# A change to a kernel

A Trainium2 kernel in raw Bass. Each change is traced through the code before it is run; then its result is given, and at the end why.

## The inputs

From the reference program:

~~~python
D_MODEL = 1024
BATCH = 1
SEQ = 512
DEPTH = 1
DEC_BATCH = 8
DEC_SEQ = 4
PAST_LEN = 256
PAGE_SIZE = 128
HEAD_DIM = 64
H_A = 4
DSA_PAIRS = ((128, 1), (512, 4), (2048, 16))
H_B_GROUP = 2
H_B = H_B_GROUP * len(DSA_PAIRS)
H_C = 6
W_A = H_A * HEAD_DIM
W_B = H_B * HEAD_DIM
W_C = H_C * HEAD_DIM
N_BRANCH = 3
MLSTM_CHUNK = 64
FORGET_BIAS = 3.0
MOBA_BLOCK = 256
MOBA_TOPK = 3
MOBA_QCHUNK = 64
REL_BUCKETS = 32
REL_MAX_DIST = 2048
D_FF = ((8 * D_MODEL + 3 * 256 - 1) // (3 * 256)) * 256
SPLIT_SIZES = (W_A, W_A, W_A, W_A, H_A, H_A, W_B, W_B, W_B, W_C, W_C, W_C, N_BRANCH * D_MODEL)
N_IN = sum(SPLIT_SIZES)
SPLIT_IDX = [int(i) for i in np.cumsum(SPLIT_SIZES)[:-1]]
EPS = 1e-6
kernel_name = 'hybrid_mlstm_dilated_moba_decoder_step'
~~~

The reference program's inputs, by name, type and shape:

~~~text
x_prompt: float32 [1, 512, 1024]
x_sample: float32 [8, 4, 1024]
state_mlstm_C: float32 [1, 8, 4, 64, 64]
state_mlstm_n: float32 [1, 8, 4, 64]
state_mlstm_m: float32 [1, 8, 4]
cache_dsa_kv1: float32 [1, 8, 128, 2, 2, 64]
cache_dsa_kv2: float32 [1, 8, 256, 2, 2, 64]
cache_dsa_kv3: float32 [1, 8, 256, 2, 2, 64]
cache_moba_k: float32 [1, 20, 128, 6, 64]
cache_moba_v: float32 [1, 20, 128, 6, 64]
page_table: int32 [8, 2]
norm_mix: float32 [1, 1024]
w_in: float32 [1, 1024, 6408]
b_if: float32 [1, 8]
mlstm_gain: float32 [1, 256]
rel_bias: float32 [32, 12]
w_br_a: float32 [1, 256, 1024]
w_br_b: float32 [1, 384, 1024]
w_br_c: float32 [1, 384, 1024]
w_out: float32 [1, 1024, 1024]
norm_ffn: float32 [1, 1024]
w_gate_up: float32 [1, 1024, 5632]
w_down: float32 [1, 2816, 1024]
norm_final: float32 [1024]
~~~

## The kernel

This version passes the check below. Parts that the changes do not touch are left out, as marked.

~~~python
from contextlib import ExitStack
import numpy as np
import concourse.bass as bass
from concourse import mybir
ALU = mybir.AluOpType
ACT = mybir.ActivationFunctionType
AXX = mybir.AxisListType.X
F32 = mybir.dt.float32
F32R = mybir.dt.float32r
P = 128
D = 1024
KD = D // P
TP, NB, TB = 512, 8, 4
TS = NB * TB
T = TP + TS
HALF = (256, T - 256)
NT = TP // P
HD = 64
HA = 4
D_FF = 2816
# ... lines 21 to 43 left out
def bias_masks():
    dist = TP - 1 - np.arange(REV)
    out = np.zeros((HEADS, REV), np.float32)
    for head in range(HEADS):
        kind, ok = kind_of(head), dist >= 0
# ... lines 49 to 79 left out
class Steps:
    def __init__(self, eng, sem):
        self.eng, self.sem, self.n = eng, sem, 0
    def do(self, ins):
        ins.then_inc(self.sem, 1)
        self.n += 1
        return self.n
    def sync(self):
        self.eng.wait_ge(self.sem, self.n)
    def then(self, ins):
        self.do(ins)
        self.sync()
# ... lines 92 to 101 left out
def build(nc, I, O, X):
    with ExitStack() as ctx:
# ... lines 104 to 106 left out
        ctx.enter_context(nc.sbuf_tensor("whole", [P, (top - low) // 4 - 16], F32))
        sems = {}
        def sem(name):
            if name not in sems:
                sems[name] = ctx.enter_context(nc.semaphore(name))
            return sems[name]
        class Map:
# ... lines 114 to 116 left out
            def __call__(self, name, shape, dt=F32):
                n = 4 * int(np.prod(shape[1:]))
                assert self.at + n <= self.end, (name, self.at, n, self.end)
                t = nc.alloc_sbuf_tensor_at(name, shape, dt, offset=self.at)
                self.at += n + (-n % 64)
                return t
        keep = Map(low)
        con = keep("con", [P, C_W])
        ident = con[:, C_ID:C_ID + P]
# ... lines 126 to 131 stand in the diff
        rstd = keep("rstd", [P, T])
        ssq = keep("ssq", [P, T])
        xT = keep("xT", [P, KD, T])
        h_at = keep.at
        h_hi = keep("h_hi", [P, KD, T], F32R)
        h_lo = keep("h_lo", [P, KD, T], F32R)
# ... lines 138 to 227 left out
        ring = [Map(a_v)("ring0", [P, 16, P]), Map(a_v + 8192)("ring1", [P, 16, P]),
                Map(a_v + 16384)("ring2", [P, 16, P]), Map(a_s)("ring3", [P, 16, P])]
# ... lines 230 to 245 left out
        TH = T // 2
        h7_hi = Map(h_at)("h7_hi", [P, KD // 2, 7, TH], F32R)
        ga = Map(h_at + 4 * (KD // 2) * 7 * TH)("ga", [P, 2, T])
# ... lines 249 to 253 left out
        sv = m("sv", [P, 8, TH])
        xs2 = m("xs2", [P, 2, TH])
        s7_lo = m("s7_lo", [P, 3, 7, TH], F32R)
        u2p5 = m("u2p5", [P, 2, TH])
        sg = sq
        o_st = Map(region)("o_st", [P, NT + 1, D])
        rt = Map(region + 4 * (NT + 1) * D)("rt", [P, 8])
        acc = ctx.enter_context(nc.psum_tensor("acc", [P, 8, 512], F32))
        def two(ap, half):
            return ap[:, HALF[0] * half:HALF[0] + HALF[1] * half]
        w_in, w_gu, w_dn, w_out = I["w_in"][0], I["w_gate_up"][0], I["w_down"][0], I["w_out"][0]
# ... lines 265 to 289 left out
        n_merge = len(blocks)
        for j in range(0, KD, 2):
            add_load([(0, 0, rows(w_out, 0, KD, j * P, 256))], KD)
        n_wout = len(blocks)
        n_all = n_wout
        ffn_load = len(loads)
        KPS = (2, 3, 3, 3)
        FIRST = (0, 2, 5, 8)
        pairs = []
# ... lines 299 to 305 left out
        NPAIR = len(pairs)
        for kind, c, j in pairs:
            if kind == "down":
                k0 = 2 * FIRST[c]
# ... lines 310 to 312 left out
        def depth(n):
            return KPS[pairs[n][1]] if pairs[n][0] == "down" else KD // 2
# ... lines 315 to 324 left out
        stream += [(NPAIR - 1, 4), (NPAIR - 1, 3)]
        pos = {np_: i for i, np_ in enumerate(stream)}
        RING, LEAD = 6, 5
        B_SLOT = {1: 0, 3: 1, 2: 2, 5: 3, 6: 4, 7: 5, 4: 6}
        def tm(i):
            return n_wout + 0.25 * i
# ... lines 331 to 337 stand in the diff
        mm_at = [0]
        holder, before = {}, {}
        n_sum = 0
        sum_at = {}
        def allot(w):
            nonlocal n_sum
            bank = n_sum % 6 if w >= n_proj + 12 else n_sum % 4 if w < 3 else n_sum % 2
# ... lines 345 to 360 left out
        mm_done, acc_ev, w_hi_done, w_lo_done = sem("mm_done"), sem("acc_ev"), sem("w_hi_done"), sem("w_lo_done")
        OLD = [(n_sum + t) % 6 for t in range(6)]
        BANK = ({"a": 6, "e": 7, "b": OLD[0], "c": OLD[1]}, {"a": OLD[2], "b": OLD[3], "c": OLD[4], "e": OLD[5]})
        RT = OLD[0]
# ... lines 365 to 375 left out
        ffn_ev, seeded, ffn_n2 = sem("ffn_ev"), sem("seeded"), sem("ffn_n2")
# ... lines 377 to 379 left out
        def place(p):
            return {2: "a", 4: "c", 7: "e", 3: "e"}[p]
        def bank(n, name):
            return acc[:, BANK[n % 2][name], 0:TH]
        def w_part(n, m, k):
            load = ffn_load + n
            v = raw[:, load % 3, 0:2 * depth(n) * 256].rearrange("p (k h n) -> p h k n", h=2, n=256)
            return v[:, k, :, P * m:P * (m + 1)]
# ... lines 388 to 396 stand in the diff
                t = (wx_lo if low else wx_hi)[:, slot, :]
            else:
                at = (n_wout - 2 + slot // 2 - 1) % 2
                t = (w_lo if low else w_hi)[:, at, 512 * (slot % 2):512 * (slot % 2 + 1)]
            return t[:, 0:depth(n) * P].rearrange("p (k n) -> p k n", n=P)
        def slot_free(eng, i):
            if i >= RING:
                eng.wait_ge(mm_done, products_done + i - RING + 1)
            elif i >= 2:
                eng.wait_ge(mm_done, mm_at[n_wout - 2 + i // 2])
            else:
                eng.wait_ge(mm_done, mm_at[n_merge])
        def w_ready(eng, n):
            load = ffn_load + n
            eng.wait_ge(w_loaded[load % 3], loaded_count[load])
        def lag(n, t):
            return tm(pos[n, 3] + (1 + t / 20 if n + 1 < NPAIR and follows(n + 1) else t))
        N_TOK = {1: slice(TH, T), 2: slice(0, TH)}
        s_tile = sv[:, 0:4, :].rearrange("p (m h) n -> p m (h n)", m=2)
        N_FINE = 7
        T_SIG, T_GATE, T_SUMS, T_BHI, T_BLO = 1.8, 2.6, 2.2, 3.4, 4.2
        lo_of_h = {s: 3 + i for i, s in enumerate((0, 3, 4, 2, 5, 6, 1))}
        def b_ready(q, slot):
            return q + 1 if q < 3 else lo_of_h[slot] + 1 if q == 3 else 3 + N_FINE + 2 * (q - 4) + (1 if slot < 4 else 2)
        def raw_block(w):
            load, kts, ncol, off = blocks[w]
            v = raw[:, load % 3, 0:kts * ncol].rearrange("p (k n) -> p k n", n=ncol)
# ... lines 424 to 429 stand in the diff
                sp.wait_ge(w_lo_done, n_wout + pos[n - 3 - ffn_load, 3] + 1)
            elif n >= 3:
                sp.wait_ge(w_lo_done, last_block[n - 3] + 1)
            for k0, c0, src in parts:
# ... lines 434 to 439 stand in the diff
            if w >= 2:
                act.wait_ge(mm_done, mm_at[w - 1])
            c = HD if w == 0 else P
            nc.scalar.activation(split_block(w_hi, w)[:, :, 0:c], raw_block(w)[:, :, 0:c], ACT.Copy).then_inc(w_hi_done, 1)
        def split_lo(dve, w):
            dve.wait_ge(w_hi_done, w + 1)
            if w == 0:
                both = split_block(w_hi, w)
                nc.vector.tensor_tensor(both[:, :, HD:P], raw_block(w)[:, :, 0:HD], both[:, :, 0:HD].bitcast(F32),
                                        ALU.subtract).then_inc(w_lo_done, 1)
                return
            nc.vector.tensor_tensor(split_block(w_lo, w), raw_block(w), split_block(w_hi, w).bitcast(F32),
                                    ALU.subtract).then_inc(w_lo_done, 1)
# ... lines 453 to 470 left out
        def summed(w, n):
            idx, bank = groups[w][n][0:2]
# ... lines 473 to 504 left out
        def store_tok(pool, t):
# ... lines 506 to 509 left out
            done = k_stored[k_stores.index(t) % 2] if s == 0 else sem("v_stored")
            if name[1] == "b":
                lw = min((128, 512, 2048)[i], TP)
                order = "(i p) s h d -> p i s (h d)" if i == 0 else "(p i) s h d -> p i s (h d)"
                dst = o_pkv[i][0, 0].rearrange(order, p=P)[:, :, s, :]
                pool.dma_start(dst, prompt[:, NT - lw // P:NT, :]).then_inc(done, 16)
                n = LW[i]
                dst = o_skv[i][0, :, n - TB:n, s].rearrange("b t h d -> b t (h d)")
                pool.dma_start(dst, sample).then_inc(done, 16)
            else:
                o_p, o_s = ((o_pk, o_sk), (o_pv, o_sv))[s]
                dst = o_p[0, 0].rearrange("(i p) h d -> p i (h d)", p=P)[:, :, P * i:P * (i + 1)]
                pool.dma_start(dst, prompt).then_inc(done, 16)
                dst = o_s[0].rearrange("b t h d -> (b t) (h d)")[:, P * i:P * (i + 1)]
# ... lines 524 to 532 left out
        for u, (i, heads) in enumerate(units):
            off, mine = 0, []
            for h in heads:
                k0 = 0
# ... lines 537 to 573 left out
        for n, (_, q) in enumerate(ring_order):
# ... lines 575 to 598 left out
        with nc.Block() as blk:
# ... lines 600 to 682 left out
            def _(pool):
# ... lines 684 to 718 left out
                def factors():
# ... lines 720 to 722 left out
                    for s in range(2):
                        at = 2 * 2 * NT * P * s
# ... lines 725 to 779 left out
                    pool.dma_start(S4[r0:r0 + TS, q, 2 * P - w:2 * P + TB], src).then_inc(sem("mask_in"), 16)
                pool.wait_ge(sem("qk4"), len(k_steps))
                set_to(Ppad[:, :, :, :], 0.0, "ppad")
                for k in range(KD):
                    for c in (1, 2):
# ... lines 785 to 809 stand in the diff
                        kind, c, j = pairs[n]
                        if kind == "gate":
                            yield lag(n, T_GATE)
                            for m in range(2):
                                pool.wait_ge(sem("sg_done"), 2 * j + m + 1)
                                nc.gpsimd.tensor_tensor(ga[:, m, :], ga[:, m, :], sg[:, m, :], ALU.mult).then_inc(sem("t_done"), 1)
# ... lines 816 to 823 left out
            def _(pe):
                def rstd_rows():
# ... lines 826 to 829 left out
                    for i in range(NT + 1):
# ... lines 831 to 833 left out
                        nc.tensor.matmul(out, ones[0:n, :], diag[0:n, i, 0:n], start=True, stop=True).then_inc(sem("rstd_mm"), 1)
# ... lines 835 to 997 left out
                def scores(n):
                    u, i, h, k0, off = segs[n]
# ... lines 1000 to 1007 left out
                def turn_p(n):
                    u, i, h, k0, off = segs[n]
# ... lines 1010 to 1018 left out
                def outputs(n):
                    u, i, h, k0, off = segs[n]
# ... lines 1021 to 1041 left out
                def sample():
# ... lines 1043 to 1049 left out
                    def turn_k(n):
# ... lines 1051 to 1054 left out
                        tiles, done, count = ring_tiles("k", q)
# ... lines 1056 to 1065 left out
                    for n, (m, batches) in enumerate(k_steps):
# ... lines 1067 to 1074 left out
                        for i, b in enumerate(batches):
                            for c in range(2):
                                ins = nc.tensor.matmul(scores4(q)[:, 2 * P - w:2 * P], Qpad[:, m % 2, b, :], KTs[n % 2][:, c, w * i:w * (i + 1)],
                                                       start=b == 0 and c == 0, stop=b == NB - 1 and c == 1, skip_group_check=True)
                        ins.then_inc(sem("qk4"), 1)
                def second_norm():
                    yield tm(2)
# ... lines 1082 to 1087 stand in the diff
                        nc.tensor.matmul(bank(n, name), h7_hi[:, 0, 0, 0:P], h7_hi[:, 0, 0, :], start=True, stop=True)
                def product(i):
                    n, p = stream[i]
                    kind, c, j = pairs[n]
                    hi, lo, slot = w_slot(i, False), w_slot(i, True), B_SLOT[p]
                    b_his, b_los, q0 = (s7_hi, s7_lo, 4 + FIRST[c]) if kind == "down" else (h7_hi, h7_lo, 0)
                    name = {1: "a", 2: "a", 5: "e", 3: "e", 6: "b", 7: "c", 4: "c"}[p]
                    pe.wait_ge(w_lo_done, n_wout + i + 1)
                    if p == 1 and n >= 2:
                        pe.wait_ge(ffn_ev, evacs[n - 2, 2])
                    if p == 5 and n >= 2:
                        pe.wait_ge(ffn_ev, evacs[n - 2, 3])
                    if p in (6, 7):
                        pe.wait_ge(seeded, seeds[n, "b" if p == 6 else "c"])
                    if p == 4:
                        pe.wait_ge(ffn_ev, evacs[n, 7])
# ... lines 1104 to 1112 left out
                def sample_outputs():
# ... lines 1114 to 1124 left out
                    for j, (q, c) in enumerate(pv):
                        tiles, done, count = ring_tiles("v", q)
# ... lines 1127 to 1186 left out
                for w in range(n_all):
                    pe.wait_ge(w_lo_done, w + 1)
# ... lines 1189 to 1194 left out
                pe.wait_ge(b_lo, 2 * KD + 1)
                for i, (n, p) in enumerate(stream):
                    side.until(tm(i))
                    if i == 0:
                        pe.wait_ge(acc_ev, n_sum - 4)
# ... lines 1200 to 1206 stand in the diff
                    return P if i < NT else TS
                def y_turned(i, ks):
                    n = out_rows(i)
                    for k in ks:
                        ins = nc.tensor.transpose(acc[0:n, y_bank(i) + k // 4, P * (k % 4):P * (k % 4 + 1)],
                                                  xT[:, k, P * i:P * i + n], ident)
                    return ins
                pe.wait_ge(ffn_ev, evacs[NPAIR - 2, 3])
                pe.wait_ge(sem("ssq_done"), KD + KD - 1)
                for i in range(NT + 1):
                    n = out_rows(i)
                    nc.tensor.matmul(acc[0:n, RT, i:i + 1], ssq[:, P * i:P * i + n], ones[:, 0:1], start=i == 0, stop=False,
                                     skip_group_check=True)
                pe.wait_ge(sem("xg_done"), KD - 1)
                y_turned(0, range(4))
                pe.wait_ge(sem("sq_done"), KD + KD)
# ... lines 1223 to 1226 left out
                ins.then_inc(sem("rt_mm"), 1)
# ... lines 1228 to 1237 left out
            def _(act):
# ... lines 1239 to 1245 left out
                    nc.scalar.activation(ssx[:, :], ssx[:, :], ACT.Sqrt, bias=eps[:, :], scale=1.0 / D).then_inc(sem("std_done"), 1)
# ... lines 1247 to 1273 left out
                def mlstm():
# ... lines 1275 to 1290 left out
                    for u in range(HA * NT):
# ... lines 1292 to 1302 left out
                        bias = by_tok[:, HA * i + h:HA * i + h + 1]
# ... lines 1304 to 1309 left out
                    for h in range(HA):
                        ins = nc.scalar.activation(W[0:TS, 1, TS * h:TS * (h + 1)], W[0:TS, 1, TS * h:TS * (h + 1)], ACT.Exp,
                                                   bias=by_tok[0:TS, 32 + h:33 + h])
# ... lines 1313 to 1380 left out
                def turned(n):
                    u, i, h, k0, off = segs[n]
# ... lines 1383 to 1402 left out
                def gates():
                    for w in range(n_proj, n_merge):
                        if info[w][0] == "gate":
                            _, j, r = info[w]
# ... lines 1407 to 1436 left out
                def merge():
# ... lines 1438 to 1450 left out
                    for k in range(KD):
# ... lines 1452 to 1455 left out
                        nc.scalar.activation(s_tile[:, k % 2, :], xT[:, k, :], ACT.Copy, scale=vecs[:, 8 + k:9 + k]).then_inc(sem("hs_done"), 1)
                        if k >= 2:
                            act.wait_ge(sem("ssq_done"), k - 1)
                        nc.scalar.activation(sq[:, k % 2, :], xT[:, k, :], ACT.Square).then_inc(sem("sq_done"), 1)
                def b_his(q, slots, hi):
                    nc.scalar.copy(hi[:, slots, :], sv[:, 1 + slots.start:1 + slots.stop, :]).then_inc(b_hi, 1)
                def h_parts():
                    for q in range(3):
                        yield n_merge + 2 * q + 2.5
                        act.wait_ge(sem("b_sum"), 4 * q + 4)
                        b_his(q, slice(0, 7), h7_hi[:, q])
                    yield n_wout - 0.55
                    act.wait_ge(sem("hs_done"), KD - 1)
                    b_his(3, slice(0, 1), h7_hi[:, 3])
                    act.wait_ge(sem("b_sum"), 13)
                    b_his(3, slice(3, 4), h7_hi[:, 3])
                    yield n_wout + 0.04
                    act.wait_ge(sem("b_sum"), 14)
                    b_his(3, slice(4, 5), h7_hi[:, 3])
                    act.wait_ge(sem("hs_done"), KD)
                    b_his(3, slice(1, 3), h7_hi[:, 3])
                    act.wait_ge(sem("b_sum"), 16)
                    b_his(3, slice(5, 7), h7_hi[:, 3])
                def w_highs():
                    for i in range(len(stream)):
                        n, p = stream[i]
# ... lines 1482 to 1489 stand in the diff
                        yield tm(i + 1)
                        act.wait_ge(mm_done, products_done + i + 1)
                        if what == "b":
                            src, dst = bank(n, "a"), bank(n, "b")
                        elif what == "c":
                            if n >= 2:
                                act.wait_ge(ffn_ev, evacs[n - 2, 4])
                            src, dst = bank(n, "b"), bank(n, "c")
                        elif what == "u2":
                            if n >= 1:
                                act.wait_ge(ffn_ev, evacs[n - 1, 3])
                            src, dst = bank(n, "b"), u2p5[:, 0, :]
                        else:
                            if n >= 1:
                                act.wait_ge(ffn_ev, evacs[n - 1, 7])
                            src, dst = bank(n, "e"), u2p5[:, 1, :]
                        nc.scalar.copy(dst, src).then_inc(seeded, 1)
                def gating():
                    for n, (kind, c, j) in enumerate(pairs):
                        if kind == "gate":
                            yield lag(n, T_SIG)
                            act.wait_ge(ffn_ev, evacs[n, 3])
                            act.wait_ge(ffn_n2, n + 1)
                            if j >= 1:
                                act.wait_ge(sem("t_done"), 2 * j)
                            else:
                                act.wait_ge(sem("ssq_done"), KD)
                            for m in range(2):
                                nc.scalar.activation(sg[:, m, :], ga[:, m, :], ACT.Sigmoid).then_inc(sem("sg_done"), 1)
                        if kind == "up":
                            for part, count in ((slice(0, 4), 16 + 4 * j + 1), (slice(4, 7), 16 + 4 * j + 4)):
                                yield lag(n, T_BHI + part.start / 4)
                                act.wait_ge(sem("b_sum"), count)
                                b_his(4 + j, part, s7_hi[:, j - FIRST[c]])
                def feed():
# ... lines 1525 to 1531 stand in the diff
                        yield tm(pos[n, 3] + 1.3)
                        if k == 0:
                            nc.scalar.activation(spare[:, :], one[:, :], ACT.Sqrt)
                        act.wait_ge(ffn_ev, evacs[n, 3])
                        act.wait_ge(ffn_n2, n + 1)
                        if k >= 2:
                            act.wait_ge(sem("ssq_done"), KD + k - 1)
                        nc.scalar.activation(sq[:, k % 2, :], xT[:, k, :], ACT.Square).then_inc(sem("sq_done"), 1)
                        nc.scalar.activation(xT[:, k, :], xT[:, k, :], ACT.Copy, scale=vecs[:, 16 + k:17 + k]).then_inc(sem("xg_done"), 1)
# ... lines 1541 to 1544 left out
                def x_hi(half):
                    for k in range(KD):
                        act.wait_ge(sem("x_tr"), 4 * half + k // 2 + 1)
                        nc.scalar.activation(h_hi[:, k, HB * half:HB * (half + 1)], x_bank(k, half), ACT.Copy,
                                             scale=vecs[:, k:k + 1]).then_inc(sem("h_hi_done"), 1)
# ... lines 1550 to 1563 left out
                nc.scalar.copy(xT[:, :, TP:T], acc[:, 7, 0:KD * TS].rearrange("p (k n) -> p k n", n=TS)).then_inc(sem("xs_ev"), 1)
                squares(1), squares(2)
                x_hi(1)
                side = Side(rstd_rows(), turn(), mlstm(), dilated(), attention(), gates(), sample(), sample_low(), sample_softmax(), merge(), h_parts(),
                            bank_seeds(), w_highs(), gating(), feed())
                for w in range(n_all):
                    side.until(w + 0.05)
# ... lines 1571 to 1582 stand in the diff
                    nc.scalar.activation(o_st[0:n, i, 0:512], acc[0:n, y_bank(i), :], ACT.Copy, scale=rt[0:n, i:i + 1]).then_inc(sem("y_left"), 1)
            @blk.vector
            def _(dve):
                v = Steps(dve, sem("dve_step"))
                def evac(w, half):
                    if w < n_proj:
                        name, i = kinds[w]
                        idx, src, ready = summed(w, half)
                        dve.wait_ge(mm_done, ready)
# ... lines 1592 to 1600 left out
                        if name[0] == "v":
# ... lines 1602 to 1604 left out
                            dst = v_st[:, n % 2, :]
                        elif name == "oa":
                            dst = oaT[:, i, :]
                        else:
                            dst = (qT if name[0] == "q" else kT)[:, Q0[name[1]] + i, :]
# ... lines 1610 to 1617 left out
                        if far(name, i):
# ... lines 1619 to 1621 left out
                            dst = strided(dst[:, 0:TP])[:, n // NT * half:n // NT * (half + 1), :]
# ... lines 1623 to 1626 left out
                    elif w < n_merge and info[w][0] == "gate":
                        _, j, r = info[w]
# ... lines 1629 to 1638 left out
                    elif w < n_merge:
                        k = info[w][1]
                        g, n = gs[(k // 2) % 2], k % 2
                        for c in ((0,) if half == 0 else (1, 2)):
# ... lines 1643 to 1647 left out
                            for hf in range(2):
                                idx, src, ready = summed(w, 2 * c + hf)
                                dve.wait_ge(mm_done, ready)
                                nc.vector.scalar_tensor_tensor(two(gated_part(k, c), hf), two(g[:, 2 * c + n, :], hf), 1.0, src,
                                                               ALU.add, ALU.mult).then_inc(acc_ev, 1)
                            dve.wait_ge(acc_ev, summed(w, 2 * c + 1)[0] + 1)
                            nc.vector.nop().then_inc(sem("gated"), 1)
                    elif w < n_wout:
                        k = w - n_merge
                        idx, src, ready = summed(w, half)
                        dve.wait_ge(mm_done, ready)
                        nc.vector.tensor_tensor(two(xT[:, k, :], half), src, two(xT[:, k, :], half), ALU.add).then_inc(acc_ev, 1)
                        if half == 1:
                            add_squares(k, 0)
                def add_squares(k, base):
                    dve.wait_ge(sem("sq_done"), base + k + 1)
                    if k == 0:
                        nc.vector.tensor_copy(ssq[:, :], sq[:, 0, :]).then_inc(sem("ssq_done"), 1)
                    else:
# ... lines 1667 to 1673 stand in the diff
                def h_parts():
# ... lines 1675 to 1693 stand in the diff
                    dve.wait_ge(b_hi, 2 * KD + 5)
                    b_low(slice(3, 4), hi, lo)
                    yield n_wout + 0.01
                    dve.wait_ge(sem("hs_done"), KD)
                    dve.wait_ge(sem("b_sum"), 13)
# ... lines 1699 to 1705 stand in the diff
                    b_low(slice(2, 3), hi, lo)
                    dve.wait_ge(b_hi, 2 * KD + 8)
                    b_low(slice(5, 6), hi, lo)
                    yield n_wout + 0.5
                    b_low(slice(6, 7), hi, lo)
                    b_low(slice(1, 2), hi, lo)
                def w_lows():
                    for i in range(len(stream)):
                        n, p = stream[i]
                        yield tm(i - LEAD) + 0.01 if i >= 4 else n_wout - 0.9 + 0.05 * i
                        dve.wait_ge(w_hi_done, n_wout + i + 1)
                        nc.vector.tensor_tensor(w_slot(i, True), w_source(n, p), w_slot(i, False).bitcast(F32),
                                                ALU.subtract).then_inc(w_lo_done, 1)
# ... lines 1719 to 1725 stand in the diff
                        kind, c, j = pairs[n]
# ... lines 1727 to 1749 stand in the diff
                        dve.wait_ge(ffn_ev, evacs[n, 3])
# ... lines 1751 to 1774 stand in the diff
                                b_low(part, s7_hi[:, j - FIRST[c]], s7_lo[:, j - FIRST[c]])
                        if n >= NPAIR - KD // 2:
                            for k in (2 * j, 2 * j + 1):
                                if k < KD - 1:
                                    yield tm(pos[n, 3] + 2.2 + 0.6 * (k % 2))
                                    add_squares(k, KD)
                def merge():
                    for i, n in enumerate(Y_PART):
                        yield T_SA + T_P + len(pv) * D_PV + (0.12, 0.12, 0.2, 0.2, 0.21, 0.4, 0.5, 0.6, 0.9)[i]
                        dve.wait_ge(sem("y_hi_done"), i + 1)
                        nc.vector.tensor_tensor(y_part(y_lo, n), y_made(n), y_part(y_hi, n).bitcast(F32),
                                                ALU.subtract).then_inc(sem("y_lo_done"), 1)
                    for w in range(n_proj, n_merge):
                        if info[w][0] == "br":
# ... lines 1789 to 1791 left out
                            nc.vector.scalar_tensor_tensor(mg_lo[:, k, :], mt[:, 0, :], 0.5, mg_hi[:, k, :].bitcast(F32),
                                                           ALU.mult, ALU.subtract).then_inc(sem("mg_lo_done"), 1)
                def rstd_rows():
                    yield 0.5
                    dve.wait_ge(sem("std_done"), 1)
# ... lines 1797 to 1808 left out
                def mlstm():
# ... lines 1810 to 1893 left out
                    for h in range(HA):
                        p = par(h)
                        at = QpA[p:p + HD, h // 2, 0, 0:1]
# ... lines 1897 to 2027 left out
                def biased(u):
# ... lines 2029 to 2038 left out
                    c0 = P * (NT - 1 - i + k0)
# ... lines 2040 to 2051 left out
                def collect(n):
                    _, i, h, k0, off = segs[n]
# ... lines 2054 to 2089 left out
                def queries():
                    for m, q in enumerate(Q_ORDER):
# ... lines 2092 to 2096 left out
                        parts = []
                        for h in range(2):
                            p = HD * h
                            for c in (0, HD):
                                at = Qpad[p:p + HD, m % 2, 0, c + TS * h:c + TS * h + 1]
# ... lines 2102 to 2150 left out
                def sample_collect():
# ... lines 2152 to 2154 left out
                    for j, (q, c) in enumerate(pv):
# ... lines 2156 to 2163 left out
                        at = Ppad[:, j % 2, 0, 0:1]
                        nc.vector.tensor_copy(bass.AP(at.tensor, at.offset, [at.ap[0], [TS, 2], [P + TB, NB], [1, TB]]),
                                              src.rearrange("p (h b t) -> p h b t", h=2, t=TB)).then_inc(sem("pp_done"), 1)
                def sample_back():
                    yield T_SA + T_P + 0.15 + len(pv) * D_PV
                    dve.wait_ge(sem("ob_tr"), 1)
                    for h in range(2):
# ... lines 2171 to 2176 stand in the diff
                        dve.wait_ge(sem("h_hi_done"), KD * half + 2 * (k // 2) + 2)
                        sl = slice(HB * half, HB * (half + 1))
                        nc.vector.scalar_tensor_tensor(h_lo[:, k, sl], x_bank(k, half), vecs[:, k:k + 1],
                                                       h_hi[:, k, sl].bitcast(F32), ALU.mult, ALU.subtract).then_inc(sem("h_lo_done"), 1)
# ... lines 2181 to 2191 left out
                nc.vector.tensor_tensor(h_lo[:, :, TP:T], xg[:, :, :], h_hi[:, :, TP:T].bitcast(F32),
                                        ALU.subtract).then_inc(sem("xs_lo"), 1)
                x_kept(2)
                x_kept(3)
                x_lo(1)
                split_lo(dve, 1)
# ... lines 2198 to 2204 stand in the diff
                        split_lo(dve, w + 1)
                    side.until(w + 0.5)
                    evac(w, 0)
                    side.until(w + 1)
# ... lines 2209 to 2218 stand in the diff
                    nc.vector.tensor_scalar(o_st[0:n, i, 512:D], acc[0:n, y_bank(i) + 1, :], rt[0:n, i:i + 1], None,
                                            ALU.mult).then_inc(sem("y_right"), 1)
    return nc
OUT_SHAPES = [
    (1, TP, D), (NB, TB, D), (1, 1, HA, HD, HD), (1, 1, HA, HD), (1, 1, HA),
# ... lines 2224 to 2232 left out
    arrays.update(con=wide_constants(), rowc=row_constants(), scan=scan_constants(), oh=bias_selectors(), bmask=bias_masks())
# ... lines 2234 to 2245 left out
~~~

## The check

Each version is built for the chip and then run in the instruction-level simulator with its race detector on. The run must end, and the outputs must be finite and agree with the reference within bounds. A version can fail by a data race, a semaphore race, a deadlock, NaN or inf, wrong values, a read of memory that it has not written, or a refusal by the build. The simulator fills memory that was never written with NaN and refuses most reads of bytes that still belong to an earlier tile. The race detector takes semaphore waits and drains, with what follows from them, as order. Queue order serves between TensorE's matmuls and transposes, except in the row-tile case below; on another engine it does not order a compute instruction's write after an earlier compute instruction's read, whatever the distance. It also counts as data races, when nothing orders them, two engines on one PSUM bank and 32-partition quadrant, reads included; two matmuls from different row tiles of one tiling mode into one bank and quadrant; and two Pool instructions in which different Q7 cores both read or both write the same 16 partitions, the cores being counted from each operand's start partition. A wait on an engine's compute instruction covers its earlier compute instructions. Most reads of SBUF or PSUM bytes last written under another tensor's name are refused, padding included.

## Change 1, to the kernel above

~~~diff
--- before.py
+++ after.py
@@ -126,6 +126,7 @@
         rowc = keep("rowc", [HA, R_W])
         vecs = keep("vecs", [P, 26])
         ones = keep("ones", [P, P])
+        rtok = keep("rtok", [P, 16])
         eps = keep("eps", [P, 1])
         one = keep("one", [P, 1])
         spare = keep("spare", [P, 1])
@@ -331,7 +332,7 @@
         w_loaded = [sem(f"w_loaded{i}") for i in range(3)]
         loaded_count, seen = [], [0, 0, 0]
         for n, (parts, _) in enumerate(loads):
-            seen[n % 3] += 16 * len(parts)
+            seen[n % 3] += 16 * (len(parts) + (2 if n >= ffn_load else 0))
             loaded_count.append(seen[n % 3])
         last_block = {b[0]: w for w, b in enumerate(blocks)}
         groups = []
@@ -388,9 +389,12 @@
         def w_sum(n, i):
             return wsum[:, n % 2, i, 0:depth(n) * P].rearrange("p (k n) -> p k n", n=P)
         def w_source(n, p):
-            if p in (1, 2, 4, 7):
-                return w_part(n, *{1: (0, 0), 2: (0, 1), 4: (1, 1), 7: (1, 0)}[p])
-            return w_sum(n, 0 if p == 5 else 1)
+            if p in (5, 6):
+                return w_sum(n, p - 5)
+            return w_part(n, *{1: (0, 0), 2: (0, 1), 3: (0, 1), 4: (1, 1), 7: (1, 0)}[p])
+        in_chain = sorted([(tm(pos[n, 1] - 9), n, 5) for n in range(NPAIR)] + [(tm(pos[n, 1] - 6.5), n, 6) for n in range(NPAIR)]
+                          + [(tm(pos[n, 2] - LEAD + 0.4), n, 3) for n in range(NPAIR)])
+        chain_at = {(n, p): z + 1 for z, (_, n, p) in enumerate(in_chain)}
         def w_slot(i, low):
             slot, (n, p) = i % RING, stream[i]
             if slot < 2:
@@ -424,6 +428,17 @@
             return v[:, :, off:off + P]
         def split_block(t, w):
             return t[:, w % 2, 0:blocks[w][1] * P].rearrange("p (k n) -> p k n", n=P)
+        def first_terms(sp, n):
+            kind, c, j = pairs[n]
+            w, k0, c0 = (w_dn, 2 * FIRST[c], 0) if kind == "down" else (w_gu, 0, D_FF if kind == "up" else 0)
+            if n >= 2:
+                sp.wait_ge(w_lo_done, n_wout + pos[n - 2, 3] + 1)
+            else:
+                sp.wait_ge(mm_done, mm_at[n_merge])
+            for z, m in ((0, 1), (1, 0)):
+                at = c0 + (2 * j + m) * P
+                src = w[k0 * P:(k0 + 2 * depth(n)) * P, at:at + P].rearrange("(k h p) n -> p h k n", h=2, p=P)[:, 0]
+                sp.dma_start(w_sum(n, z), src).then_inc(w_loaded[(ffn_load + n) % 3], 16)
         def load_weights(sp, n):
             parts, ncol = loads[n]
             if n - 3 >= ffn_load:
@@ -434,6 +449,8 @@
                 k, mcol = src.shape[1], src.shape[2]
                 dst = raw[:, n % 3, k0 * ncol:(k0 + k) * ncol].rearrange("p (k n) -> p k n", n=ncol)
                 sp.dma_start(dst[:, :, c0:c0 + mcol], src).then_inc(w_loaded[n % 3], 16)
+            if n >= ffn_load:
+                first_terms(sp, n - ffn_load)
         def split_hi(act, w):
             load = blocks[w][0]
             act.wait_ge(w_loaded[load % 3], loaded_count[load])
@@ -785,25 +802,27 @@
                         pool.wait_ge(sem("gated"), 3 * k + c + 1)
                         st.then(nc.gpsimd.tensor_tensor(mt[:, 0, :], mt[:, 0, :], gated_part(k, c), ALU.add))
                     nc.gpsimd.nop().then_inc(sem("mg_done"), 1)
+                chain, alone = sem("sum_chain"), sem("sum_alone")
+                def add_to(out, in_, done):
+                    pool.dma_start(out, in_, accum_op=ALU.add).then_inc(done, 16)
                 def w_sums():
-                    for n in range(NPAIR):
-                        at = pos[n, 1]
-                        yield tm(at - 5)
-                        pool.wait_ge(mm_done, mm_at[n_merge])
-                        w_ready(pool, n)
-                        if n >= 2:
-                            pool.wait_ge(w_lo_done, n_wout + pos[n - 2, 3] + 1)
-                        done = sem("w_sum")
-                        nc.gpsimd.tensor_tensor(w_sum(n, 0), w_part(n, 1, 0), w_part(n, 1, 1), ALU.add).then_inc(done, 1)
-                        yield tm(at - 4)
-                        pool.wait_ge(done, 4 * n + 1)
-                        nc.gpsimd.tensor_tensor(w_sum(n, 1), w_sum(n, 0), w_part(n, 0, 0), ALU.subtract).then_inc(done, 1)
-                        yield tm(at - 2.5)
-                        nc.gpsimd.tensor_tensor(w_part(n, 1, 0), w_part(n, 0, 0), w_part(n, 1, 0), ALU.subtract).then_inc(done, 1)
-                        yield tm(at - 1)
-                        pool.wait_ge(done, 4 * n + 3)
-                        pool.wait_ge(w_lo_done, n_wout + pos[n, 6] + 1)
-                        nc.gpsimd.tensor_tensor(w_sum(n, 1), w_part(n, 0, 1), w_sum(n, 1), ALU.subtract).then_inc(done, 1)
+                    pool.wait_ge(mm_done, mm_at[n_merge])
+                    for z, (time, n, p) in enumerate(in_chain):
+                        yield time
+                        if p == 5:
+                            w_ready(pool, n)
+                            if n:
+                                pool.wait_ge(alone, 16 * n)
+                            add_to(w_part(n, 1, 0), w_part(n, 0, 0), alone)
+                        if z:
+                            pool.wait_ge(chain, 16 * z)
+                        if p == 5:
+                            add_to(w_sum(n, 0), w_part(n, 1, 1), chain)
+                        elif p == 6:
+                            add_to(w_sum(n, 1), w_sum(n, 0), chain)
+                        else:
+                            pool.wait_ge(w_lo_done, n_wout + pos[n, 2] + 1)
+                            add_to(w_part(n, 0, 1), w_sum(n, 1), chain)
                 def gated_up():
                     g = 0
                     for n in range(NPAIR):
@@ -1082,6 +1101,10 @@
                     pe.wait_ge(sem("ssq_done"), KD)
                     for half in range(2):
                         ins = nc.tensor.matmul(acc[:, OLD[4 + half], 0:HALF[half]], ones[:, :], two(ssq, half), start=True, stop=True)
+                    for i in range(NT + 1):
+                        n = P if i < NT else TS
+                        ins = nc.tensor.matmul(acc[0:n, OLD[4], 300 + i:301 + i], ssq[:, P * i:P * i + n], ones[:, 0:1], start=True, stop=True,
+                                               skip_group_check=True)
                     ins.then_inc(sem("ssq_mm"), 1)
                 def claim(n):
                     for name in ("b", "c"):
@@ -1200,7 +1223,7 @@
                         claim(0)
                     if (n, p) == (1, 1):
                         pe.wait_ge(acc_ev, n_sum)
-                        pe.wait_ge(sem("std_done"), 3)
+                        pe.wait_ge(sem("std_done"), 5)
                         claim(1)
                     product(i)
                 def out_rows(i):
@@ -1482,8 +1505,10 @@
                         yield tm(i - LEAD) + 0.005 if i >= 4 else n_wout - 0.94 + 0.05 * i
                         w_ready(act, n)
                         slot_free(act, i)
-                        if p in (5, 6, 7, 3):
-                            act.wait_ge(sem("w_sum"), 4 * n + {5: 1, 6: 2, 7: 3, 3: 4}[p])
+                        if p in (5, 6, 3):
+                            act.wait_ge(sem("sum_chain"), 16 * chain_at[n, p])
+                        if p == 7:
+                            act.wait_ge(sem("sum_alone"), 16 * (n + 1))
                         nc.scalar.activation(w_slot(i, False), w_source(n, p), ACT.Copy).then_inc(w_hi_done, 1)
                 def bank_seeds():
                     for i, n, what in copies:
@@ -1525,7 +1550,10 @@
                     yield tm(2.5)
                     act.wait_ge(sem("ssq_mm"), 1)
                     for half in range(2):
-                        nc.scalar.activation(two(rstd, half), acc[:, OLD[4 + half], 0:HALF[half]], ACT.Sqrt, bias=eps[:, :],
+                        nc.scalar.activation(two(ssq, half), acc[:, OLD[4 + half], 0:HALF[half]], ACT.Sqrt, bias=eps[:, :],
+                                             scale=1.0 / D).then_inc(sem("std_done"), 1)
+                    for n, c in ((P, slice(0, NT)), (TS, slice(NT, NT + 1))):
+                        nc.scalar.activation(rtok[0:n, c], acc[0:n, OLD[4], 300 + c.start:300 + c.stop], ACT.Sqrt, bias=eps[0:n, :],
                                              scale=1.0 / D).then_inc(sem("std_done"), 1)
                     for k in range(KD):
                         n = NPAIR - KD // 2 + k // 2
@@ -1571,12 +1599,9 @@
                     if w + 1 < n_all:
                         split_hi(act, w + 1)
                 side.until(Side.END / 2)
-                act.wait_ge(sem("rt_mm"), 1)
-                act.wait_ge(sem("rt_done"), 1)
-                nc.scalar.activation(rt[:, 0:NT], acc[:, RT, 0:NT], ACT.Sqrt, bias=eps[:, :], scale=1.0 / D).then_inc(sem("rt_std"), 1)
-                nc.scalar.activation(rt[0:TS, NT:NT + 1], acc[0:TS, RT, NT:NT + 1], ACT.Sqrt, bias=eps[0:TS, :],
-                                     scale=1.0 / D).then_inc(sem("rt_std"), 1)
-                act.wait_ge(sem("rt_done"), 2)
+                act.wait_ge(sem("rt_done"), 3)
+                nc.scalar.activation(rt[:, 0:NT + 1], rt[:, 0:NT + 1], ACT.Sqrt, bias=eps[:, :], scale=1.0 / D).then_inc(sem("rt_std"), 1)
+                act.wait_ge(sem("rt_done"), 4)
                 for i in range(NT + 1):
                     n = P if i < NT else TS
                     act.wait_ge(sem("y_tr"), i + 1)
@@ -1667,7 +1692,11 @@
                         dve.wait_ge(sem("ssq_done"), base + k)
                         nc.vector.tensor_tensor(ssq[:, :], ssq[:, :], sq[:, k % 2, :], ALU.add).then_inc(sem("ssq_done"), 1)
                 def b_sum(out, a, b, name):
-                    nc.vector.tensor_tensor(sv[:, out, :], sv[:, a, :], sv[:, b, :], ALU.subtract).then_inc(sem(name), 1)
+                    if out in (5, 7):
+                        ins = nc.vector.scalar_tensor_tensor(sv[:, out, :], sv[:, a, :], -1.0, sv[:, b, :], ALU.mult, ALU.subtract)
+                    else:
+                        ins = nc.vector.tensor_tensor(sv[:, out, :], sv[:, a, :], sv[:, b, :], ALU.subtract)
+                    ins.then_inc(sem(name), 1)
                 def b_low(slots, hi, lo):
                     nc.vector.tensor_tensor(lo[:, slots, :], sv[:, 1 + slots.start:1 + slots.stop, :], hi[:, slots, :].bitcast(F32),
                                             ALU.subtract).then_inc(b_lo, 1)
@@ -1675,19 +1704,19 @@
                     for q in range(3):
                         yield n_merge + 2 * q + 2.2
                         dve.wait_ge(sem("hs_done"), 2 * q + 2)
-                        b_sum(4, 0, 1, "b_sum")
+                        b_sum(4, 1, 0, "b_sum")
                         b_sum(6, 2, 0, "b_sum")
                         dve.wait_ge(sem("b_sum"), 4 * q + 1)
                         b_sum(5, 2, 4, "b_sum")
                         dve.wait_ge(sem("b_sum"), 4 * q + 3)
-                        b_sum(7, 3, 5, "b_sum")
+                        b_sum(7, 5, 3, "b_sum")
                         yield n_merge + 2 * q + 2.7
                         dve.wait_ge(b_hi, 2 * KD + q + 1)
                         b_low(slice(0, 7), h7_hi[:, q], h7_lo[:, q])
                     hi, lo = h7_hi[:, 3], h7_lo[:, 3]
                     yield n_wout - 0.6
                     dve.wait_ge(sem("hs_done"), KD - 1)
-                    b_sum(4, 0, 1, "b_sum")
+                    b_sum(4, 1, 0, "b_sum")
                     yield n_wout - 0.4
                     dve.wait_ge(b_hi, 2 * KD + 4)
                     b_low(slice(0, 1), hi, lo)
@@ -1699,7 +1728,7 @@
                     b_sum(5, 2, 4, "b_sum")
                     b_sum(6, 2, 0, "b_sum")
                     dve.wait_ge(sem("b_sum"), 14)
-                    b_sum(7, 3, 5, "b_sum")
+                    b_sum(7, 5, 3, "b_sum")
                     dve.wait_ge(b_hi, 2 * KD + 6)
                     b_low(slice(4, 5), hi, lo)
                     dve.wait_ge(b_hi, 2 * KD + 7)
@@ -1719,7 +1748,11 @@
                 def results():
                     yield tm(3.1)
                     dve.wait_ge(sem("std_done"), 3)
-                    v.then(nc.vector.reciprocal(rstd[:, :], rstd[:, :]))
+                    v.then(nc.vector.reciprocal(rstd[:, :], ssq[:, :]))
+                    up_of = {}
+                    for n, (kind, c, j) in enumerate(pairs):
+                        if kind == "up":
+                            up_of[j] = n
                     for i, (n, p) in enumerate(stream):
                         if p not in (7, 2, 4, 3):
                             continue
@@ -1727,23 +1760,41 @@
                         m, half = {2: (0, 1), 3: (0, 2), 4: (1, 1), 7: (1, 2)}[p]
                         yield tm(i + 1)
                         dve.wait_ge(mm_done, products_done + i + 1)
-                        dst = xT[:, 2 * j + m, N_TOK[half]] if kind == "down" else (ga if kind == "gate" else s_tile)[:, m, N_TOK[half]]
+                        tok = N_TOK[half]
+                        dst = xT[:, 2 * j + m, tok] if kind == "down" else (ga if kind == "gate" else s_tile)[:, m, tok]
                         if p == 7 and kind == "gate" and j:
-                            dve.wait_ge(sem("s_done"), 2 * j)
+                            dve.wait_ge(ffn_n2, up_of[j - 1] + 1)
                         if p == 7 and kind == "up":
                             dve.wait_ge(b_lo, 2 * KD + 3 + N_FINE + 2 * j)
-                        if p == 7 and kind == "down" and n:
+                            dve.wait_ge(sem("t_done"), 2 * j + 2)
+                        if p == 7 and kind == "down":
                             dve.wait_ge(ffn_n2, n)
+                            if c == 0 and j == 0:
+                                v.sync()
                         if p in (7, 3):
                             dve.wait_ge(seeded, seeds[n, "p5" if p == 7 else "u2"])
-                            src, other = (bank(n, "c"), u2p5[:, 1, :]) if p == 7 else (bank(n, "e"), u2p5[:, 0, :])
                             if kind == "down":
                                 dst = xs2[:, m, :]
-                            nc.vector.tensor_tensor(dst, src, other, ALU.add).then_inc(ffn_ev, 1)
+                        if p == 7:
+                            ins = nc.vector.scalar_tensor_tensor(dst, bank(n, "c"), -1.0, u2p5[:, 1, :], ALU.mult, ALU.subtract)
+                        elif p == 3:
+                            ins = nc.vector.tensor_tensor(dst, bank(n, "e"), u2p5[:, 0, :], ALU.add)
                         elif kind == "down":
-                            nc.vector.tensor_tensor(dst, bank(n, place(p)), dst, ALU.add).then_inc(ffn_ev, 1)
+                            ins = nc.vector.tensor_tensor(dst, dst, bank(n, place(p)), ALU.add if p == 2 else ALU.subtract)
                         else:
-                            nc.vector.tensor_tensor(dst, bank(n, place(p)), rstd[:, N_TOK[half]], ALU.mult).then_inc(ffn_ev, 1)
+                            factor = rstd[:, tok] if kind == "gate" else ga[:, m, tok]
+                            if p == 2:
+                                ins = nc.vector.tensor_tensor(dst, bank(n, "a"), factor, ALU.mult)
+                            else:
+                                ins = nc.vector.scalar_tensor_tensor(dst, bank(n, "c"), -1.0, factor, ALU.mult, ALU.mult)
+                        ins.then_inc(ffn_ev, 1)
+                def over_rms():
+                    yield tm(6)
+                    dve.wait_ge(sem("hs_done"), KD)
+                    dve.wait_ge(sem("sq_done"), KD)
+                    for k in range(KD):
+                        yield tm(8.5 + 2 * k)
+                        v.do(nc.vector.tensor_tensor(xT[:, k, :], xT[:, k, :], ssq[:, :], ALU.mult))
                 def second_half():
                     for n, (kind, c, j) in enumerate(pairs):
                         yield lag(n, 1.1)
@@ -1751,24 +1802,21 @@
                         if kind == "down":
                             x = xT[:, 2 * j:2 * j + 2, 0:TH]
                             nc.vector.tensor_tensor(x, x, xs2[:, :, :], ALU.add).then_inc(ffn_n2, 1)
+                        elif kind == "gate":
+                            x = ga[:, :, 0:TH]
+                            nc.vector.tensor_tensor(x, x, rstd[:, 0:TH].unsqueeze(1).broadcast_to([P, 2, TH]), ALU.mult).then_inc(ffn_n2, 1)
                         else:
-                            x = (ga if kind == "gate" else s_tile)[:, :, 0:TH]
-                            nc.vector.tensor_tensor(x, x, rstd[:, 0:TH].unsqueeze(1).broadcast_to([P, 2, TH]), ALU.mult).then_inc(ffn_n2, 1)
-                        if kind == "up":
-                            yield lag(n, 1.6)
+                            x = s_tile[:, :, 0:TH]
+                            nc.vector.tensor_tensor(x, x, ga[:, :, 0:TH], ALU.mult).then_inc(ffn_n2, 1)
+                            yield lag(n, T_SUMS)
                             dve.wait_ge(ffn_n2, n + 1)
-                            for m in range(2):
-                                dve.wait_ge(sem("t_done"), 2 * j + m + 1)
-                                nc.vector.tensor_tensor(s_tile[:, m, :], s_tile[:, m, :], ga[:, m, :], ALU.mult).then_inc(sem("s_done"), 1)
-                            yield lag(n, T_SUMS)
-                            dve.wait_ge(sem("s_done"), 2 * j + 2)
-                            b_sum(4, 0, 1, "b_sum")
+                            b_sum(4, 1, 0, "b_sum")
                             b_sum(6, 2, 0, "b_sum")
                             yield lag(n, T_SUMS + 0.2)
                             dve.wait_ge(sem("b_sum"), 16 + 4 * j + 1)
                             b_sum(5, 2, 4, "b_sum")
                             dve.wait_ge(sem("b_sum"), 16 + 4 * j + 3)
-                            b_sum(7, 3, 5, "b_sum")
+                            b_sum(7, 5, 3, "b_sum")
                             for z, part in enumerate((slice(0, 4), slice(4, 7))):
                                 yield lag(n, T_BLO + part.start / 4)
                                 dve.wait_ge(b_hi, 2 * KD + 8 + 2 * j + z + 1)
@@ -2171,6 +2219,7 @@
                         p = HD * h
                         src = acc[p:p + HD, 3, 0:3 * P].rearrange("p (q h n) -> p h q n", h=2, n=TS)[:, h]
                         nc.vector.tensor_copy(qT[p:p + HD, 2:8, TP:T], src).then_inc(sem("y4"), 1)
+                nc.vector.memset(rtok[:, :], 1.0).then_inc(sem("rt_done"), 1)
                 dve.wait_ge(sem("vecs_done"), 1)
                 def x_lo(half):
                     for k in range(KD):
@@ -2198,7 +2247,7 @@
                 x_kept(6)
                 x_kept(7)
                 side = Side(rstd_rows(), bias_rows(), mlstm(), dilated(), factors(), attention(), sample(), queries(), keys_low(), sample_sums(), sample_softmax(), sample_collect(), sample_back(), merge(),
-                            h_parts(), results(), w_lows(), second_half())
+                            h_parts(), results(), w_lows(), second_half(), over_rms())
                 for w in range(n_all):
                     side.until(w + 0.25)
                     if 1 <= w < n_all - 1:
@@ -2209,10 +2258,17 @@
                     evac(w, 1)
                 side.until(Side.END / 2)
                 dve.wait_ge(mm_done, products_done + len(stream))
-                nc.vector.memset(rt[:, :], 1.0).then_inc(sem("rt_done"), 1)
-                dve.wait_ge(sem("rt_std"), 2)
-                nc.vector.reciprocal(rt[:, :], rt[:, :]).then_inc(sem("rt_done"), 1)
-                dve.wait_ge(sem("rt_done"), 2)
+                dve.wait_ge(sem("std_done"), 5)
+                v.then(nc.vector.reciprocal(rtok[:, 0:NT + 1], rtok[:, 0:NT + 1]))
+                v.do(nc.vector.tensor_tensor(rtok[:, 8:8 + NT + 1], rtok[:, 0:NT + 1], rtok[:, 0:NT + 1], ALU.mult))
+                v.then(nc.vector.memset(rt[:, :], 1.0))
+                dve.wait_ge(sem("rt_mm"), 1)
+                nc.vector.tensor_tensor(rt[:, 0:NT], acc[:, RT, 0:NT], rtok[:, 8:8 + NT], ALU.mult).then_inc(sem("rt_done"), 1)
+                nc.vector.tensor_tensor(rt[0:TS, NT:NT + 1], acc[0:TS, RT, NT:NT + 1], rtok[0:TS, 8 + NT:9 + NT], ALU.mult).then_inc(sem("rt_done"), 1)
+                dve.wait_ge(sem("rt_std"), 1)
+                v.then(nc.vector.reciprocal(rt[:, 0:NT + 1], rt[:, 0:NT + 1]))
+                nc.vector.tensor_tensor(rt[:, 0:NT + 1], rt[:, 0:NT + 1], rtok[:, 0:NT + 1], ALU.mult).then_inc(sem("rt_done"), 1)
+                dve.wait_ge(sem("rt_done"), 4)
                 for i in range(NT + 1):
                     n = P if i < NT else TS
                     dve.wait_ge(sem("y_tr"), i + 1)
~~~

### Trace

1. Hunks in order.
 - `rtok` [P,16], a 64-byte `keep` buffer.
 - `seen` grows by 32 more per FFN load.
 - `w_source` now takes product 3 from `w_part(n,0,1)`; `in_chain` and `chain_at` are new.
 - `first_terms`: two SP DMAs into `w_sum(n,0)` and `w_sum(n,1)`.
 - Pool adds become accumulating DMAs on `sum_chain` and `sum_alone`.
 - PE adds five matmuls into bank `OLD[4]`, columns 300 to 304; its wait becomes `std_done` 5.
 - ACT writes the root into `ssq` and `rtok`.
 - `b_sum` signs, the evacuation formulas and `second_half` change; `over_rms` is new.
 - The tail computes `rt` from `rtok`, with new `rt_done` counts.

2. Weight algebra. Write w(m,h). DMA puts w10 in `w_sum(n,0)` and w00 in `w_sum(n,1)`.
 - Chain 5 gives w10+w11, chain 6 gives w00+w10+w11, and chain 3 gives w01+w00+w10+w11.
 - `sum_alone` turns w10 into w10+w00.
 - The old values were w10+w11, w10+w11-w00, w01-w10-w11+w00 and w00-w10.
 - With row m=1 negated, the old formulas give minus the new 5, minus the new 6, plus the new 3 and plus the new 7. Product 4 also needs minus w11.

3. Token terms must therefore flip for products 5, 6 and 4. `B_SLOT` sends those to sv4, sv5 and sv7.
 - New sv4 = sv1-sv0, the negative of the old.
 - sv5 = -sv2-sv4 = -(sv2-old4), negative.
 - sv7 = -sv5-sv3 = old5-sv3, negative.
 - sv6 is unchanged, for product 7.
 - So the m=1 outputs come out negated and m=0 correct. The evacuations for p=7 and p=4 are the m=1 ones, and both negate: -c-u2p5, dst-bank, and bank times -1 times factor. Products 2 and 3 keep their signs.

4. Does `first_terms` fetch the right rows? `(k h p) n` at h=0 matches the `(k h n)` layout of `w_part`. For down, k0 is 0, 4, 10, 16 with 4, 6, 6, 6 tiles, 22 in all = 2816/128. For up, the column offset is D_FF. Shapes are [P, depth, 128] on both sides.

5. Load counts. Each FFN load increments `w_loaded` by 16*len(parts)+32, the amount `loaded_count` now expects. Reuse of the semaphore by load n+3 waits for `w_lo_done` at pos[n,3]. That low split follows ACT's product 3, which follows chain (n,3), which follows Pool's `w_ready`. Both observers of the old count are behind it.

6. Does anything still use the bytes the DMAs write?
 - `w_sum(n)` reuse waits for pos[n-2,3]+1, after chain (n-2,3) and after ACT's hi and DVE's lo readings.
 - Chain 3 overwrites `w_part(n,0,1)`, which product 2 reads; it waits `w_lo_done` at pos[n,2]+1, and lo follows hi.
 - The alone DMA writes w10, whose original no other engine reads now; ACT waits `sum_alone` 16*(n+1).
 - Each accumulate waits its predecessor's full 16 on its own semaphore, so z=0 has no wait, z=1 waits 16 and the last, z=113 with 38 pairs, waits 1808. The DMA page's warnings on accumulates and on shared semaphores are thus met.
 - Accumulation is issued from GpSimd, as required. The dtype declarations of `raw` and `wsum` are left out.

7. The first two pairs: SP waits `mm_done` at mm_at[n_merge], the same bound Pool had. What `wsum` overlays is left out. That count is reached before the first output projection, so it does not itself put the Pool adds before `mg_done` behind that wait.

8. Can the chain deadlock? `(n+1,5)` now needs `first_terms(n+1)`, hence w_lo of (n-1,3), hence chain (n-1,3).
 - Keys: pos[n+1,1]-9 against pos[n-1,2]-4.6. The stream's middle is left out. Seven products per pair put the first near pos[n-1,1]+5, and the second at or below about +1.4 if product 2 is within six places of product 1.
 - For n+1=2 this is about 3 against about -1.6.
 - SP's next load waits for the same pair's product 3 anyway, so the queue head adds no new block.

9. `t_done` moves to the up pair's p=7. DVE could stall there while Pool stands at a chain entry that needs a later DVE low split. That requires pos[up,7] within about 1.6 of pos[gate,3]; the exact positions are left out. The gate's sigmoid and product are scheduled at lag 1.8 and 2.6, or 1.09 and 1.13 under `follows`, which suggests they come ahead. This remains a residual risk.

10. Are `ga` reads and writes ordered? Up p=2 and p=4 read `ga` after the p=7 wait. That p=7 comes first is implied by the `s_tile` guard on `b_lo`, which stands at p=7 only. The next gate's p=7 waits `ffn_n2` of up j-1, which covers every earlier DVE read of `ga`, the up's 0:TH product included. `second_half` still waits evacs[n,3] before its products.

11. Scaling. `ssq` becomes std, and `rstd` its reciprocal. Gate uses rstd on all tokens; up drops it. The down sums are then std times too large, and `over_rms` multiplies xT by std to match. At the tail, the square sum times rtok² is the true sum; the root, reciprocal and one more rtok give the right factor for the scaled xT. The values agree.

12. `over_rms` order. Its xT writes wait hs_done KD and sq_done KD, the ACT readers. The last runs at tm(22.5). The first down pair must follow at least two gates and two ups, about position 28, and its p=7 does `v.sync()`. That wait orders the eight products before down adds and before `add_squares` copies over `ssq`. PE read `ssq` before `ssq_mm`, which ACT awaits before overwriting it.

13. PSUM. HALF is (256, 288), so column 300 of `OLD[4]` is clear of half 0. Each small matmul is a single start, so cleared bits hurt no partial sum. ACT reads the bank after `ssq_mm`; `claim(1)` uses `OLD[4]` as bank c after std_done 5, which counts 1+2+2.

14. `rtok` is memset in full early, and ACT's writes come later through DVE-dependent waits, so rows 32..127 of column 4 hold 1. `rt_done`: memset 1, two products 3, final 4. ACT waits 3, DVE waits `rt_std` 1, both then wait 4. Squares are covered by the following `v.then`. `rt` is memset with a wait before the partial writes, so column 4 is finite. Each of those reads has one PSUM input only, legal for VectorE.

15. Weighing. No printed line yields a fault. The riskiest new access is the in-place accumulate on `w_part(n,0,1)`, closed by `pool.wait_ge(w_lo_done, n_wout + pos[n, 2] + 1)`; next is the write over `ssq`, closed by `v.sync()`. A deadlock through the unseen stream order is the main alternative. The forecast is a pass.

Verdict before the run: it passes the check (chance of passing: 77 in 100).

### Result

The version passed the check. It also gave the right result on a Trainium2 chip.

## Why change 1 passed

A near version failed with a data race:

~~~text
RaceCondition: Single-core race (core 0)
READ(wsum_156) without proper synchronization with prior op WRITE(wsum_156) that updates w_loaded0 to 288, but this READ only waited on w_loaded0 >= 240. Both are SDMA packets (numbered per (queue, engine) ring, over the whole run, in the order their producers registered them): prior is packets on HWDGE queue of SP (qSPDynamicHW) engines 0,1,2,3,4,5,6,7,8,9,10,11,12,13,14,15 (#178 on engine 0); current is packets on SWDGE queue 0 (qPoolDynamic) engines 0,1,2,3,4,5,6,7,8,9,10,11,12,13,14,15 (#78 on engine 0): different DMA queues, and nothing but a waited semaphore orders packets across queues. [cut]
[cut]
~~~

From that version to this one:

~~~diff
--- before.py
+++ after.py
@@ -433,5 +433,5 @@
             w, k0, c0 = (w_dn, 2 * FIRST[c], 0) if kind == "down" else (w_gu, 0, D_FF if kind == "up" else 0)
             if n >= 2:
-                sp.wait_ge(w_lo_done, n_wout + pos[n - 2, 6] + 1)
+                sp.wait_ge(w_lo_done, n_wout + pos[n - 2, 3] + 1)
             else:
                 sp.wait_ge(mm_done, mm_at[n_merge])
~~~

The easiest place to break is the reuse of the two `wsum` slots. `first_terms(sp, n)` has SP overwrite `w_sum(n, 0)` and `w_sum(n, 1)`, the slots of pair n-2. The last user of `w_sum(n-2, 1)` is not a weight split but a Pool DMA: `add_to(w_part(n, 0, 1), w_sum(n, 1), chain)`.

Here `sp.wait_ge(w_lo_done, n_wout + pos[n - 2, 3] + 1)` keeps it right. DVE's low split of product 3 waits for ACT's high split. That waits for `sum_chain` at `16 * chain_at[n, p]`, so the DMA has completed, its source read included.

The near version waited at `pos[n - 2, 6]`. That shows only that product 6's split had consumed the sum; the DMA for product 3 still had to read it. The message reports an SP write of wsum that takes `w_loaded0` to 288, and a Pool-queue read that had waited only for 240. With 48 per load, if such a load has one part, 240 is the count before pair n's load and 288 is pair n's last increment. The reader is then likely the product-3 add of pair n-2, whose own loads count on another `w_loaded` semaphore.

The message states the rule that only a waited semaphore orders packets across queues. The DMA page likewise makes the completion semaphore the available order.

The trace in hindsight. Step 6 decided it: "`w_sum(n)` reuse waits for pos[n-2,3]+1, after chain (n-2,3)" is the exact line the near version lacks, though step 15 ranked the accumulate on `w_part(n,0,1)` as riskier. The recount holds: 11 gates, 11 ups and 16 downs make 38 pairs, 114 chain entries, and a last wait of 16*113 = 1808.

Steps 8, 9, 10 and 12 leaned on the left-out order of `stream`, and steps 6 and 7 on left-out declarations or overlays. The pass settles the deadlock doubts of steps 8 and 9 for this build, as well as the sign and scaling algebra. The correct chip result supports the values there; it does not prove every ordering.

To carry over. When compute adds become DMAs that read a shared slot, make the slot's next writer wait for something that follows the last such DMA's completion semaphore, not only for the engine split that consumed the slot's value.
